# A change to a kernel

A Trainium2 kernel in raw Bass. Each change is traced through the code before it is run; then its result is given, and at the end why.

## The inputs

From the reference program:

~~~python
D_MODEL = 2048
BATCH = 1
SEQ = 256
DEPTH = 2
CHUNK = 64
Q_BLOCK = 128
HEAD_DIM = 128
N_HEADS = D_MODEL // HEAD_DIM
H_SB = N_HEADS // 3
H_FOX = N_HEADS // 3
H_DIFF = N_HEADS - H_SB - H_FOX
MIX_WIDTH = N_HEADS * HEAD_DIM
DIFF_HALF = HEAD_DIM // 2
N_IN = 3 * MIX_WIDTH + H_FOX
N_EXPERTS = 16
N_GROUPS = 4
EXPERTS_PER_GROUP = N_EXPERTS // N_GROUPS
TOP_K = 2
D_EXPERT = D_MODEL // 4
EPS = 1e-6
kernel_name = 'hybrid_diff_sb_fox_groupmoe_trunk'
_drawn_inputs = setup_inputs
def setup_inputs(seed: int = 0) -> dict:
    key = jax.random.key(seed)
    ks = jax.random.split(key, 24)
    f32 = jnp.float32
    nrm = lambda k, shape, sc: jax.random.normal(k, shape, f32) * sc
    gain = lambda k, shape: 1.0 + 0.02 * jax.random.normal(k, shape, f32)
    res_scale = (2.0 * DEPTH) ** -0.5
    return {
        'x': jax.random.normal(ks[0], (BATCH, SEQ, D_MODEL), f32),
        'attn_norm': gain(ks[1], (DEPTH, D_MODEL)),
        'w_in': nrm(ks[2], (DEPTH, D_MODEL, N_IN), D_MODEL ** -0.5),
        'b_forget': jax.random.uniform(ks[3], (DEPTH, H_FOX), f32, 1.0, 6.0),
        'qnorm_diff': gain(ks[4], (DEPTH, DIFF_HALF)),
        'knorm_diff': gain(ks[5], (DEPTH, DIFF_HALF)),
        'lam_q1': nrm(ks[6], (DEPTH, DIFF_HALF), 0.1),
        'lam_k1': nrm(ks[7], (DEPTH, DIFF_HALF), 0.1),
        'lam_q2': nrm(ks[8], (DEPTH, DIFF_HALF), 0.1),
        'lam_k2': nrm(ks[9], (DEPTH, DIFF_HALF), 0.1),
        'subln_diff': gain(ks[10], (DEPTH, HEAD_DIM)),
        'onorm_sb': gain(ks[11], (DEPTH, HEAD_DIM)),
        'qnorm_fox': gain(ks[12], (DEPTH, HEAD_DIM)),
        'knorm_fox': gain(ks[13], (DEPTH, HEAD_DIM)),
        'onorm_fox': gain(ks[14], (DEPTH, HEAD_DIM)),
        'w_out': nrm(ks[15], (DEPTH, MIX_WIDTH, D_MODEL), MIX_WIDTH ** -0.5 * res_scale),
        'ffn_norm': gain(ks[16], (DEPTH, D_MODEL)),
        'w_router': nrm(ks[17], (D_MODEL, N_EXPERTS), D_MODEL ** -0.5),
        'router_bias': nrm(ks[18], (N_EXPERTS,), 0.01),
        'w_gate': nrm(ks[19], (DEPTH, N_EXPERTS, D_MODEL, D_EXPERT), D_MODEL ** -0.5),
        'w_up': nrm(ks[20], (DEPTH, N_EXPERTS, D_MODEL, D_EXPERT), D_MODEL ** -0.5),
        'w_down': nrm(ks[21], (DEPTH, N_EXPERTS, D_EXPERT, D_MODEL), D_EXPERT ** -0.5 * res_scale),
    }
def setup_inputs(seed=0):
    import zlib
    import numpy as np
    out = dict(_drawn_inputs(seed))
    spreads = {}
    factors = {}
    for name, (base, spread) in spreads.items():
        noise = np.random.default_rng([zlib.crc32(name.encode()), seed]).standard_normal(out[name].shape)
        drawn = base * np.exp(spread * noise) if base else spread * noise
        out[name] = jnp.asarray(drawn.astype(out[name].dtype))
    for name, factor in factors.items():
        out[name] = (out[name] * factor).astype(out[name].dtype)
    return out
~~~

## The kernel

This version passes the check below. Parts that the changes do not touch are left out, as marked.

~~~python
from contextlib import ExitStack, contextmanager
import numpy as np
import concourse.bass as bass
from concourse import mybir
F32 = mybir.dt.float32
F32R = mybir.dt.float32r
I32 = mybir.dt.int32
U32 = mybir.dt.uint32
ALU = mybir.AluOpType
ACT = mybir.ActivationFunctionType
AX = mybir.AxisListType.X
P = 128
D, SEQ, DEPTH = 2048, 256, 2
NT = SEQ // P
NC = D // P
HD = 128
NH = D // HD
HB = HC = NH // 3
HA = NH - HB - HC
WIN = 3 * D
FPAD = HC + 1
# ... lines 22 to 28 stand in the diff
UNIT = 4 * COLS
HALF = UNIT // 2
PART = 2 * D * F // (P * UNIT)
IN_UNITS = WIN * D // (P * UNIT)
OUT_UNITS = D * D // (P * UNIT)
# ... lines 34 to 39 stand in the diff
QC = 3 * (HA + HB) * HD
KC, VC = QC + HC * HD, QC + 2 * HC * HD
HEADS = [(g, i) for i in range(HA) for g in "abc" if i < {"a": HA, "b": HB, "c": HC}[g]]
QKV = {"a": (QA, KA, VA), "b": (QB, KB, VB), "c": (QC, KC, VC)}
MIX = {"a": 0, "b": HA, "c": HA + HB}
HALVES_A = 4 * HA
NORMS = HALVES_A + 2 * HC
SPAN = P + SEQ
# ... lines 48 to 53 left out
    _at += _n
SMALL = _at
# ... lines 56 to 72 stand in the diff
    def put(name, v):
        t[:, CN[name][0]:CN[name][1]] = v
    put("ident", i == j)
    put("before", i < j)
    put("before2", i < j)
    put("ones", 1.0)
    put("upto", i <= j)
    put("after", i > j)
    q = np.concatenate([np.broadcast_to(i, (P, P)), np.broadcast_to(i + P, (P, SEQ))], 1)
# ... lines 82 to 88 stand in the diff
    return t
FIXED = {
# ... lines 91 to 112 left out
        self.layer = 0
# ... lines 114 to 119 left out
    def due(self, k, n=1):
        e = self.e
        self.n[k] = self.n.get(k, 0) + n
        if k in self.reg:
            if k not in self.base:
                self.base[k] = e.snap(self.reg[k])
            value = self.base[k] + self.n[k]
        else:
            a, b = FIXED[k]
            value = self.start.get(k, 0) + self.n[k] + self.layer * a
            if b:
                if "rounds" not in self.base:
                    self.base["rounds"] = e.snap(self.rounds)
                value = value + self.base["rounds"] * b
        return value
    def fence(self):
        self.e.sem_inc(self.sems["fence"], 1)
    def by(self, k, n):
        return self.due(k, n - self.n.get(k, 0))
    def ahead(self, k, n):
        value = self.due(k, n)
        self.n[k] -= n
        return value
# ... lines 143 to 149 left out
    def loop(self, cm):
        self.fence()
        self.settle()
        fixed = {k: n for k, n in self.n.items() if k not in self.reg}
        with cm as i:
            self.base.clear()
            yield i
            self.settle()
            now = {k: n for k, n in self.n.items() if k not in self.reg}
            assert all(n == fixed.get(k, 0) for k, n in now.items()), (fixed, now)
# ... lines 160 to 189 left out
def trunk(nc, x_in, in_units, forget_w, out_units, expert_units, norms, small_in, const_in, router_in,
          rows_dram, picks_dram, out):
    with ExitStack() as ctx:
        def sb(name, shape, dt=F32):
            return ctx.enter_context(nc.sbuf_tensor(name, shape, dt))
        def sem(name):
            return ctx.enter_context(nc.semaphore(name))
        bank = [ctx.enter_context(nc.psum_tensor(f"bank{i}", [P, COLS], F32)) for i in range(8)]
        x = sb("x", [P, NT, D])
        xh = sb("xh", [P, NC, SEQ], F32R)
        xl = sb("xl", [P, NC, SEQ], F32R)
        proj = sb("proj", [P, NT, WIN])
        rows = sb("rows", [P, NT, D])
        wide = sb("wide", [P, D])
        raw = sb("raw", [P, RAW, UNIT])
        wh = sb("wh", [P, CUT, HALF], F32R)
        wl = sb("wl", [P, CUT, HALF], F32R)
        const = sb("const", [P, CONST])
# ... lines 208 to 215 stand in the diff
        stat = sb("stat", [P, 3, NT, NORMS])
        soft = sb("soft", [P, 3, 4, 4])
        logf = sb("logf", [P, 3, NT, HC])
        dcum = sb("dcum", [P, NT, HC])
# ... lines 220 to 223 left out
        tok_at = sb("tok_at", [P, NE, 1], U32)
        put_at = sb("put_at", [P, NE, 1], U32)
        turned_qk = qkT[:, :, :, :].rearrange("p a b n -> p (a b n)")
        def table(at, width, form=None, **sizes):
# ... lines 228 to 233 left out
        slots = table(480, 4 * NE, "p (n k) -> p n k", k=4)
# ... lines 235 to 237 left out
        def cst(name):
            return const[:, CN[name][0]:CN[name][1]]
        def sml(name):
            return small[:, SM[name][0]:SM[name][1]]
        ident, after, upto = cst("ident"), cst("after"), cst("upto")
        before, ones = cst("before"), cst("ones")
        strict = const[:, CN["before"][0]:CN["before2"][1]]
        score = wide[:, 0:4 * SPAN].rearrange("p (a b n) -> p a b n", a=2, b=2)
# ... lines 246 to 262 stand in the diff
            S[f"scattered{i}"] = sem(f"scattered{i}")
        def tally(e, start=None, counted=(), tells=True):
            t = Tally(e, S, start, counted)
            t.again, t.tells = again[0:1, 0:1], tells
            return t
        block = ctx.enter_context(nc.Block())
        @block.sync
        def _(e):
            e.dma_start(const[:, :], const_in).then_inc(S["start_landed"], 16)
# ... lines 272 to 291 stand in the diff
            e.wait_ge(S["out_stored"], 16 * NT)
        @block.gpsimd
        def _(e):
            t_ = tally(e, start={"out_ready": 1},
                       counted=("xt_banked", "out_ready", "scattered0", "scattered1"))
            with t_.layers() as layer:
# ... lines 298 to 309 left out
                for t in range(NT):
                    e.dma_start(rows_dram[t * P:(t + 1) * P, :], rows[:, t, :]).then_inc(S["rows_stored"], 16)
                e.wait_ge(S["rows_stored"], t_.due("rows_stored", 16 * NT))
# ... lines 313 to 326 stand in the diff
                def freed(k):
                    e.wait_ge(S[f"scattered{k % 2}"], t_.due(f"scattered{k % 2}", 16))
                    t_.fence()
                    e.sem_inc(S["out_free"], 1)
                with t_.one_round():
                    e.wait_ge(S["tables_ready"], t_.due("tables_ready"))
                    t_.fence()
                    gather(0)
# ... lines 335 to 341 stand in the diff
                        if k >= 3:
# ... lines 343 to 346 left out
                for k in range(2 * NT):
                    e.dma_start(picked[k], picks_dram[k * P:(k + 1) * P, :])\
                        .then_inc(S[f"picks_landed{k // NT}"], 16)
# ... lines 350 to 363 stand in the diff
                act_(stat[:, 1, :, 0:n], stat[:, 0, :, 0:n], ACT.Ln).then_inc(S["act_done"], 1)
                e.wait_ge(S["act_done"], t_.due("act_done"))
                act_(stat[:, 1, :, 0:n], stat[:, 1, :, 0:n], ACT.Exp, scale=-0.5).then_inc(S["root_ready"], 1)
            def norm_rows():
# ... lines 368 to 370 left out
                for g in range(NC // 2):
                    e.wait_ge(S["t_banked"], t_.due("t_banked"))
                    act_(xh[:, 2 * g:2 * g + 2, :], bank[4 + g % 4][:, :].rearrange("p (c n) -> p c n", c=2),
                         ACT.Copy).then_inc(S["t_hi"], 1)
            e.wait_ge(S["start_landed"], 32)
            act_(rt[:, :, 0:NE], router_raw, ACT.Copy).then_inc(S["router_ready"], 1)
            e.wait_ge(S["router_ready"], 2)
            e.wait_ge(S["x_landed"], 16 * NT)
            with t_.layers():
# ... lines 380 to 474 left out
                for t in range(NT):
                    act_(proj[:, t, 0:D], rows[:, t, :], ACT.Square).then_inc(S["sq_ready"], 1)
                root(NH)
                for g in range(NC // 2):
                    e.wait_ge(S["t_banked"], t_.due("t_banked"))
                    for c in (2 * g, 2 * g + 1):
                        gain = sml("goa" if c < HA else "gob" if c < HA + HB else "goc")
                        last = act_(xh[:, c, :], bank[4 + g % 4][:, c % 2 * SEQ:(c % 2 + 1) * SEQ], ACT.Copy,
                                    scale=gain)
# ... lines 484 to 487 left out
                e.wait_ge(S["block_out"], t_.due("block_out", OUT_UNITS // RAW))
                e.wait_ge(S["x_ready"], t_.due("x_ready", NT))
                norm_rows()
                e.wait_ge(S["r_summed"], t_.due("r_summed"))
# ... lines 492 to 541 stand in the diff
                mm(out, xh[:, at, tok], rl, start=False, stop=False)
                return mm(out, xl[:, at, tok], rh, start=False, stop=stop)
            def turn_rows(product=None):
                for g in range(NC // 2):
                    if g >= 4:
                        e.wait_ge(S["t_lo"], t_.due("t_lo"))
                    for c in range(2):
                        for t in range(NT):
                            at = (2 * c + t) * P
# ... lines 551 to 630 left out
            def output(i):
                g, h = HEADS[i]
                b = i % 2
                at = QKV[g][2] + h * HD
# ... lines 635 to 641 left out
                for u in range(NT):
                    last = mm(bank[7][:, HD:2 * HD], wT[:, b, (1 + u) * P:(2 + u) * P],
                              proj[:, u, at:at + HD], start=(u == 0), stop=(u == 1))
                last.then_inc(S["o_banked"], 1)
# ... lines 646 to 668 stand in the diff
                    e.wait_ge(S["out_ready"], t_.due("out_ready"))
                    e.wait_ge(S["act_lo"], t_.due("act_lo"))
                e.wait_ge(S["lo_ready"], t_.due("lo_ready"))
                k = h // 2
# ... lines 673 to 686 stand in the diff
                    elif h < 2 * PART and not first:
# ... lines 688 to 697 stand in the diff
            with t_.layers():
# ... lines 699 to 703 left out
                few_columns(4, FPAD, fc, range(NC)).then_inc(S["f_banked"], 1)
# ... lines 705 to 742 left out
                with t_.one_round():
                    for k in range(NE):
                        e.wait_ge(S["chosen_ready"], t_.due("chosen_ready"))
                        for t in range(NT):
                            last = mm(bank[6][:, 4 * k:4 * k + 4], chosen[:, k % 2, t, :], info[:, t, k, :],
# ... lines 748 to 773 stand in the diff
                    for h in range(2 * RAW):
                        cut(h)
                        if h == 3 and behind is not None:
# ... lines 777 to 784 left out
                e.wait_ge(S["cut_free"], t_.due("cut_free", 2 * RAW * n))
# ... lines 786 to 788 left out
                e.wait_ge(S["block_out"], t_.due("block_out", n))
# ... lines 790 to 796 left out
                v.tensor_tensor(r, y, y, ALU.mult).then_inc(S["dve_done"], 1)
                e.wait_ge(S["dve_done"], t_.due("dve_done"))
                v.tensor_tensor(r, r, ms, ALU.mult).then_inc(S["dve_done"], 1)
                e.wait_ge(S["dve_done"], t_.due("dve_done"))
                v.tensor_scalar(r, r, -0.5, 1.5, ALU.mult, ALU.add).then_inc(S["dve_done"], 1)
                e.wait_ge(S["dve_done"], t_.due("dve_done"))
                v.tensor_tensor(r, r, y, ALU.mult).then_inc(S["dve_done"], 1)
                e.wait_ge(S["dve_done"], t_.due("dve_done"))
            def norm_rows():
# ... lines 806 to 817 left out
                for g in range(NC // 2):
                    e.wait_ge(S["t_hi"], t_.due("t_hi"))
                    k = slice(2 * g, 2 * g + 2)
                    v.tensor_tensor(xl[:, k, :], bank[4 + g % 4][:, :].rearrange("p (c n) -> p c n", c=2),
                                    xh[:, k, :].bitcast(F32), ALU.subtract).then_inc(S["t_lo"], 1)
# ... lines 823 to 828 left out
            v.tensor_tensor(rt[:, :, NE:2 * NE], router_raw, rt[:, :, 0:NE].bitcast(F32), ALU.subtract)\
# ... lines 830 to 840 stand in the diff
                e.wait_ge(S["small_landed"], t_.due("small_landed", 32))
                e.wait_ge(S["f_hi"], t_.due("f_hi"))
                v.tensor_tensor(fc[:, :, FPAD:], fcr[:, :, :], fc[:, :, 0:FPAD].bitcast(F32), ALU.subtract)\
# ... lines 844 to 849 left out
                for k in range(2):
                    ins = v.tensor_tensor_reduce(out=scratch, in0=vec[:, 2 * k, :], in1=vec[:, 2 * k + 1, :],
                                                 scale=1.0, scalar=0.0, op0=ALU.mult, op1=ALU.add,
                                                 accum_out=lam[:, k:k + 1])
                    if k == 0:
                        ins.then_inc(S["dve_done"], 1)
# ... lines 856 to 858 left out
                v.tensor_tensor(lam[:, 2:3], lam[:, 0:1], lam[:, 1:2], ALU.subtract).then_inc(S["dve_done"], 1)
# ... lines 860 to 922 left out
                        v.tensor_tensor(z, w, z, ALU.subtract).then_inc(S["dve_done"], 1)
# ... lines 924 to 933 left out
                            ins = v.scalar_tensor_tensor(out=score[:, b, k, :], in0=cst("ndist"), scalar=slope,
                                                         in1=bank[2 * b + k][:, 0:SPAN], op0=ALU.mult, op1=ALU.add)
# ... lines 936 to 971 left out
                def turned(i):
# ... lines 973 to 982 left out
                    v.tensor_tensor(wT[:, b, :], w, strict, ALU.mult).then_inc(S["aT_ready"], 1)
# ... lines 984 to 992 left out
                e.sem_inc(S["gain_free"], 1)
                for t in range(NT):
                    e.wait_ge(S["sq_ready"], t_.due("sq_ready"))
                    ins = v.tensor_reduce(stat[:, 0, t, 0:NH],
# ... lines 997 to 1002 stand in the diff
                for g in range(NC // 2):
# ... lines 1004 to 1011 left out
                def to_x(j, b):
# ... lines 1013 to 1015 left out
                    last.then_inc(S["block_out"], 1)
# ... lines 1017 to 1024 left out
                for t in range(NT):
                    ins = v.tensor_copy(route[:, 0, t, :], bank[t][:, NE:2 * NE])
# ... lines 1027 to 1032 left out
                v.tensor_scalar(R(0), R(0), 1.0, None, ALU.add).then_inc(S["dve_done"], 1)
# ... lines 1034 to 1042 left out
                v.tensor_tensor(pairs[:, :, 5:6], m[:, :, 2:3], m[:, :, 3:4], ALU.add).then_inc(S["dve_done"], 1)
                e.wait_ge(S["dve_done"], t_.due("dve_done"))
                v.tensor_reduce(few[:, 0, :], pairs[:, :, :], AX, ALU.max).then_inc(S["dve_done"], 1)
                e.wait_ge(S["dve_done"], t_.due("dve_done"))
                by = lambda k: few[:, k, :].rearrange("p (t g) -> p t g", t=NT)
                v.tensor_reduce(few[:, 1, 0:NT], by(0), AX, ALU.max).then_inc(S["dve_done"], 1)
                e.wait_ge(S["dve_done"], t_.due("dve_done"))
                v.tensor_tensor(by(2), by(0), over(few[:, 1, 0:NT], NG), ALU.is_ge).then_inc(S["dve_done"], 1)
                e.wait_ge(S["dve_done"], t_.due("dve_done"))
                v.tensor_tensor(few[:, 2, :], few[:, 2, :], cst("gcode"), ALU.mult).then_inc(S["dve_done"], 1)
                e.wait_ge(S["dve_done"], t_.due("dve_done"))
                v.tensor_reduce(few[:, 3, 0:NT], by(2), AX, ALU.max).then_inc(S["dve_done"], 1)
                e.wait_ge(S["dve_done"], t_.due("dve_done"))
                v.tensor_tensor(by(2), by(2), over(few[:, 3, 0:NT], NG), ALU.is_equal).then_inc(S["dve_done"], 1)
                e.wait_ge(S["dve_done"], t_.due("dve_done"))
                v.tensor_scalar(few[:, 2, :], few[:, 2, :], BIG, -BIG, ALU.mult, ALU.add).then_inc(S["dve_done"], 1)
                e.wait_ge(S["dve_done"], t_.due("dve_done"))
                v.tensor_tensor(G(2), G(1), over(few[:, 2, :], EG), ALU.add).then_inc(S["dve_done"], 1)
# ... lines 1061 to 1063 left out
                    v.tensor_reduce(few[:, 4, 0:NT], R(2), AX, ALU.max).then_inc(S["dve_done"], 1)
                    e.wait_ge(S["dve_done"], t_.due("dve_done"))
                    v.tensor_tensor(R(3), R(2), over(few[:, 4, 0:NT], NE), ALU.is_ge).then_inc(S["dve_done"], 1)
                    e.wait_ge(S["dve_done"], t_.due("dve_done"))
                    v.tensor_tensor(R(3), R(3), ecode, ALU.mult).then_inc(S["dve_done"], 1)
                    e.wait_ge(S["dve_done"], t_.due("dve_done"))
                    v.tensor_reduce(few[:, 5, 0:NT], R(3), AX, ALU.max).then_inc(S["dve_done"], 1)
                    e.wait_ge(S["dve_done"], t_.due("dve_done"))
                    v.tensor_tensor(R(k), R(3), over(few[:, 5, 0:NT], NE), ALU.is_equal).then_inc(S["dve_done"], 1)
# ... lines 1073 to 1079 left out
                v.tensor_tensor(R(6), R(0), R(7), ALU.mult).then_inc(S["dve_done"], 1)
                e.wait_ge(S["dve_done"], t_.due("dve_done"))
                v.tensor_reduce(few[:, 4, 0:NT], R(6), AX, ALU.add).then_inc(S["dve_done"], 1)
# ... lines 1083 to 1085 left out
                token = over(cst("token"), NE)
# ... lines 1087 to 1094 left out
                v.scalar_tensor_tensor(out=R(3),
                                       in0=bank[5][:, 0:NT * NE].rearrange("p (t n) -> p t n", t=NT),
                                       scalar=1.0, in1=R(7), op0=ALU.add, op1=ALU.mult).then_inc(S["dve_done"], 1)
                e.wait_ge(S["dve_done"], t_.due("dve_done"))
                v.tensor_copy(left[:, :], bank[5][:, NT * NE:(NT + 1) * NE])
                v.tensor_scalar(R(3), R(3), -1.0, None, ALU.add).then_inc(S["dve_done"], 1)
# ... lines 1101 to 1139 stand in the diff
                    e.wait_ge(S["dve_done"], t_.due("dve_done"))
                    v.tensor_reduce(more[0:1, 0:1], left[0:1, :], AX, ALU.max).then_inc(S["dve_done"], 1)
# ... lines 1142 to 1148 left out
                            last = v.tensor_scalar(chosen[:, k % 2, t, :], cst("slot"), route[:, 3, t, k:k + 1],
                                                   None, ALU.is_equal)
# ... lines 1151 to 1158 left out
                    for k, at in ((0, tok_at), (1, put_at)):
                        v.scalar_tensor_tensor(out=at[:, :, 0], in0=slots[:, :, k], scalar=-1.0,
# ... lines 1161 to 1178 stand in the diff
                        ins = v.tensor_tensor(x[:, t, :], x[:, t, :], picked[k * NT + t], ALU.add)
                    ins.then_inc(S["dve_done"], 1)
                    e.wait_ge(S["dve_done"], t_.due("dve_done"))
                e.sem_inc(S["x_ready"], NT)
# ... lines 1183 to 1203 left out
    def put(name, a):
        small[:, :, SM[name][0]:SM[name][1]] = a
# ... lines 1206 to 1231 left out
~~~

## The check

Each version is built for the chip and then run in the instruction-level simulator with its race detector on. The run must end, and the outputs must be finite and agree with the reference within bounds. A version can fail by a data race, a semaphore race, a deadlock, NaN or inf, wrong values, a read of memory that it has not written, or a refusal by the build. The simulator fills memory that was never written with NaN and refuses most reads of bytes that still belong to an earlier tile.

## Change 1, to the kernel above

~~~diff
--- before.py
+++ after.py
@@ -22,7 +22,8 @@
 NE, NG, F = 16, 4, D // 4
 EG = NE // NG
 EPS = 1e-6
-SLOTS = P
+SLOTS = P // 2
+STACK = 2 * SLOTS
 BIG = 1e30
 NOWHERE = 1048576.0
 COLS = 512
@@ -34,6 +35,7 @@
 EXP_UNITS = 3 * D * F // (P * UNIT)
 NBLOCKS = (IN_UNITS + OUT_UNITS) // 4
 RAW = 4
+DEEP = 8
 CUT = 4
 QA, KA, VA = 0, HA * HD, 2 * HA * HD
 QB, KB, VB = 3 * HA * HD, (3 * HA + HB) * HD, (3 * HA + 2 * HB) * HD
@@ -56,17 +58,18 @@
 CN = {}
 _at = 0
 for _name, _n in (("ident", P), ("before", P), ("ones", P), ("before2", P), ("upto", P), ("after", P),
-                  ("ndist", SPAN), ("causal", P), ("slot", P), ("token", NT), ("gcode", NT * NG),
+                  ("ndist", SPAN), ("causal", P), ("slot", P), ("fold", SLOTS), ("token", NT), ("gcode", NT * NG),
                   ("ecode", NT * NE), ("rbias", NE)):
     CN[_name] = (_at, _at + _n)
     _at += _n
 CONST = _at
-TURN = {False: {PART + 1: 0, PART + 3: 1, PART + 5: 2, PART + 7: 3}, True: {1: 0, 3: 1, 5: 2, 7: 3}}
-TURNED = {f: {h + CUT + 1: g for h, g in at.items()} for f, at in TURN.items()}
-SILU = PART + CUT - 1
-GATED = CUT - 1
-ACT_TURN = GATED + 1
-STORE = {2 * PART + CUT - 1: 0, 2 * PART + CUT + 1: 1, 2 * PART + CUT + 2: 2, 2 * PART + CUT + 3: 3}
+XT = {False: {PART + 4: 0, 2 * PART + 1: 1}, True: {2: 0, PART + 2: 1}}
+XT_MOVE = {f: {h + CUT + 1: g for h, g in at.items()} for f, at in XT.items()}
+GATE_OUT = PART + CUT - 1
+GATE_TURN = PART + 1
+UP_OUT = CUT - 1
+UP_TURN = 1
+STORE = {2 * PART + CUT - 1: 0, 2 * PART + CUT: 1, 2 * PART + CUT + 1: 2, 2 * PART + CUT + 2: 3}
 def shape_constants():
     t = np.zeros((P, CONST), np.float32)
     i, j = np.arange(P)[:, None], np.arange(P)[None, :]
@@ -82,7 +85,8 @@
     k = np.concatenate([np.arange(P), np.arange(SEQ)])[None, :]
     put("ndist", np.where(k // 64 <= q // 64, -np.abs(q - k), -BIG))
     put("causal", np.where(j <= i, 0.0, -BIG))
-    put("slot", j)
+    put("slot", j % SLOTS)
+    put("fold", i % SLOTS == np.arange(SLOTS)[None, :])
     put("token", np.arange(P)[:, None] + P * np.arange(NT)[None, :] + 1)
     put("gcode", np.tile(NG - np.arange(NG), NT)[None, :])
     put("ecode", np.tile(NE - np.arange(NE), NT)[None, :])
@@ -208,8 +212,7 @@
         small = sb("small", [P, SMALL])
         qkT = sb("qkT", [P, 2, 2, SEQ])
         wT = sb("wT", [P, 2, SPAN])
-        actTh = sb("actTh", [P, F // P, SLOTS], F32R)
-        actTl = sb("actTl", [P, F // P, SLOTS], F32R)
+        actT = sb("actT", [P, F // P, STACK], F32R)
         fc = sb("fc", [P, NC, 2 * FPAD], F32R)
         fcr = sb("fcr", [P, NC, FPAD])
         rt = sb("rt", [P, NC, 2 * NE], F32R)
@@ -246,17 +249,23 @@
         chosen = wide[:, 0:4 * P].rearrange("p (a t n) -> p a t n", a=2, t=NT)
         router_raw = rows[:, 0, 0:NC * NE].rearrange("p (c n) -> p c n", c=NC)
         spare = proj[:, :, :].rearrange("p t n -> p (t n)")
-        gathered = [spare[:, b * D:(b + 1) * D] for b in range(2)]
-        expert_out = [spare[:, (2 + b) * D:(3 + b) * D] for b in range(2)]
-        picked = gathered + expert_out
-        act_tmp = spare[:, 4 * D:4 * D + F]
-        act_rec = spare[:, 4 * D + F:4 * D + 2 * F]
-        act = spare[:, 4 * D + 2 * F:4 * D + 3 * F]
+        ring = [raw[:, j, :] for j in range(RAW)] + [spare[:, j * UNIT:(j + 1) * UNIT] for j in range(DEEP - RAW)]
+        gathered = [spare[0:SLOTS, (4 + b) * D:(5 + b) * D] for b in range(2)]
+        picked = [spare[:, k * D:(k + 1) * D] for k in range(2 * NT)]
+        expert_out = [rows[0:SLOTS, b, :] for b in range(2)]
+        lower = wide[0:SLOTS, :]
+        stacked = [xh[:, b * (NC // 2):(b + 1) * (NC // 2), :].rearrange("p c (k n) -> p (c k) n", n=STACK)
+                   for b in range(2)]
+        turned_w = wT[:, :, :].rearrange("p a n -> p (a n)")
+        wide_act = turned_w[:, 0:F]
+        gate_act = turned_w[:, F:F + 4 * SLOTS]
+        act = turned_qk[:, 592:592 + 4 * SLOTS]
         S = {n: sem(n) for n in (
             "start_landed x_landed out_stored router_ready hi_ready lo_ready cut_free block_out "
-            "xt_banked xt_hi xt_lo sig_exp act_ready act_banked act_hi act_lo sq_ready silu_ready out_ready out_free "
+            "xt_banked xt_hi xt_lo gate_out gate_turned up_out up_turned sig_exp act_ready act_hi act_lo lower_ready "
+            "sq_ready out_ready out_free proj_free "
             "act_done dve_done fence").split() + [k for k in FIXED if k not in ("cut_free", "block_out")]}
-        for i in range(RAW):
+        for i in range(DEEP):
             S[f"raw_landed{i}"] = sem(f"raw_landed{i}")
         for i in range(2):
             S[f"gather_landed{i}"] = sem(f"gather_landed{i}")
@@ -272,20 +281,22 @@
             e.dma_start(router_raw, router_in).then_inc(S["start_landed"], 16)
             for t in range(NT):
                 e.dma_start(x[:, t, :], x_in[t * P:(t + 1) * P, :]).then_inc(S["x_landed"], 16)
-            t_ = tally(e, counted=("lo_ready",))
-            def load(units, at):
-                for j in range(RAW):
-                    e.wait_ge(S["lo_ready"], t_.due("lo_ready", 2))
-                    e.dma_start(raw[:, j, :], units[bass.ds(at + j, 1)].rearrange("o p n -> (o p) n"))\
+            t_ = tally(e, counted=("lo_ready", "proj_free"))
+            def load(units, at, slots=RAW):
+                for j in range(slots):
+                    e.wait_ge(S["lo_ready"], t_.due("lo_ready", 2) + 2 * (DEEP - slots))
+                    e.dma_start(ring[j], units[bass.ds(at + j, 1)].rearrange("o p n -> (o p) n"))\
                         .then_inc(S[f"raw_landed{j}"], 16)
             with t_.layers() as layer:
                 with t_.loop(e.Fori(0, IN_UNITS // RAW)) as i:
                     load(in_units, layer * IN_UNITS + i * RAW)
                 with t_.loop(e.Fori(0, OUT_UNITS // RAW)) as i:
                     load(out_units, layer * OUT_UNITS + i * RAW)
+                e.wait_ge(S["proj_free"], t_.due("proj_free"))
+                t_.fence()
                 with t_.one_round():
-                    with t_.loop(e.Fori(0, NE * EXP_UNITS // RAW)) as i:
-                        load(expert_units, layer * (NE * EXP_UNITS) + i * RAW)
+                    with t_.loop(e.Fori(0, NE * EXP_UNITS // DEEP)) as i:
+                        load(expert_units, layer * (NE * EXP_UNITS) + i * DEEP, DEEP)
             e.wait_ge(S["x_ready"], NT * (2 * DEPTH + 1))
             for t in range(NT):
                 e.dma_start(out[t * P:(t + 1) * P, :], x[:, t, :]).then_inc(S["out_stored"], 16)
@@ -313,14 +324,14 @@
                 t_.fence()
                 def gather(k):
                     e.indirect_dma_start(gathered[k % 2], None, rows_dram[:, :],
-                                         bass.IndirectOffsetOnAxis(ap=tok_at[:, k % NE, :], axis=0),
+                                         bass.IndirectOffsetOnAxis(ap=tok_at[0:SLOTS, k % NE, :], axis=0),
                                          bounds_check=SEQ - 1, oob_is_err=False)\
                         .then_inc(S[f"gather_landed{k % 2}"], 16)
                 def scatter(k):
                     e.wait_ge(S["out_ready"], t_.due("out_ready"))
                     t_.fence()
                     e.indirect_dma_start(picks_dram[:, :],
-                                         bass.IndirectOffsetOnAxis(ap=put_at[:, k, :], axis=0),
+                                         bass.IndirectOffsetOnAxis(ap=put_at[0:SLOTS, k, :], axis=0),
                                          expert_out[k % 2], None,
                                          bounds_check=2 * SEQ - 1, oob_is_err=False)\
                         .then_inc(S[f"scattered{k % 2}"], 16)
@@ -335,7 +346,7 @@
                     gather(1)
                     for k in range(NE + 2):
                         if k < NE:
-                            e.wait_ge(S["xt_banked"], t_.due("xt_banked", 4))
+                            e.wait_ge(S["xt_banked"], t_.due("xt_banked", 2))
                             t_.fence()
                         if k + 2 < NE:
                             gather(k + 2)
@@ -350,14 +361,15 @@
         @block.scalar
         def _(e):
             act_ = nc.scalar.activation
-            t_ = tally(e, start={"block_out": 2}, counted=(
-                "cut_free", "block_out", "raw_landed0", "raw_landed1", "raw_landed2", "raw_landed3",
-                "xt_banked", "act_banked", "out_free", "act_done"))
-            def cut(h):
+            t_ = tally(e, start={"block_out": 2, "out_ready": 0}, counted=(
+                "cut_free", "block_out", *(f"raw_landed{j}" for j in range(DEEP)),
+                "xt_banked", "gate_turned", "act_ready", "out_ready", "act_done"))
+            def cut(h, slots=RAW, first=0):
+                j = (first + h // 2) % slots
                 if h % 2 == 0:
-                    e.wait_ge(S[f"raw_landed{h // 2 % RAW}"], t_.due(f"raw_landed{h // 2 % RAW}", 16))
+                    e.wait_ge(S[f"raw_landed{j}"], t_.due(f"raw_landed{j}", 16))
                 e.wait_ge(S["cut_free"], t_.due("cut_free"))
-                act_(wh[:, h % CUT, :], raw[:, h // 2 % RAW, h % 2 * HALF:(h % 2 + 1) * HALF], ACT.Copy)\
+                act_(wh[:, h % CUT, :], ring[j][:, h % 2 * HALF:(h % 2 + 1) * HALF], ACT.Copy)\
                     .then_inc(S["hi_ready"], 1)
             def root(n):
                 e.wait_ge(S["log_ready"], t_.due("log_ready"))
@@ -492,50 +504,64 @@
                 act_(route[:, 0, :, :], route[:, 0, :, :], ACT.Exp, scale=-1.0).then_inc(S["r_exp"], 1)
                 def rows_hi(b, g):
                     e.wait_ge(S["xt_banked"], t_.due("xt_banked"))
-                    act_(xh[:, 4 * g:4 * g + 4, b * P:(b + 1) * P],
-                         bank[6 + g % 2][:, :].rearrange("p (c n) -> p c n", c=4), ACT.Copy)\
-                        .then_inc(S["xt_hi"], 1)
+                    act_(stacked[b][:, 8 * g:8 * g + 8, 0:SLOTS],
+                         bank[7][:, :].rearrange("p (c n) -> p c n", n=SLOTS), ACT.Copy).then_inc(S["xt_hi"], 1)
+                def gate_out():
+                    act_(wide_act, bank[0][:, :], ACT.Copy).then_inc(S["gate_out"], 1)
+                def gate_exp():
+                    e.wait_ge(S["gate_turned"], t_.due("gate_turned"))
+                    act_(gate_act, bank[6][:, 0:4 * SLOTS], ACT.Exp, scale=-1.0).then_inc(S["sig_exp"], 1)
+                def up_out(k):
+                    act_(wide_act, bank[1][:, :], ACT.Copy,
+                         scale=slots[:, bass.ds(k, 1), 2:3].rearrange("p a b -> p (a b)"))\
+                        .then_inc(S["up_out"], 1)
                 def act_hi():
-                    e.wait_ge(S["act_banked"], t_.due("act_banked"))
-                    act_(actTh[:, :, :], bank[6][:, :].rearrange("p (c n) -> p c n", c=4), ACT.Copy)\
+                    e.wait_ge(S["act_ready"], t_.due("act_ready"))
+                    act_(actT[:, :, 0:SLOTS], act.rearrange("p (c n) -> p c n", n=SLOTS), ACT.Copy)\
                         .then_inc(S["act_hi"], 1)
-                def store(b, k):
+                def store(k):
                     if k == 0:
-                        e.wait_ge(S["out_free"], t_.due("out_free"))
-                    ins = act_(expert_out[b][:, k * COLS:(k + 1) * COLS], bank[2 + k][:, :], ACT.Copy)
-                    if k == 3:
-                        ins.then_inc(S["out_ready"], 1)
-                def step(b, first=False, last=False):
+                        e.wait_ge(S["out_ready"], t_.due("out_ready"))
+                    act_(lower[:, k * COLS:(k + 1) * COLS], bank[2 + k][SLOTS:STACK, :], ACT.Copy)\
+                        .then_inc(S["lower_ready"], 1)
+                def step(b, k, first=False, last=False):
+                    at = 0 if first or b == 1 else 4
                     for h in range((2 if first else 3) * PART):
-                        cut(h)
-                        if h == PART and not first:
+                        cut(h, DEEP, at)
+                        if h == UP_OUT and not first:
+                            up_out(k - 1)
+                        if h == UP_OUT + 2 and not first:
                             act_hi()
-                        if h == SILU:
-                            act_(act_tmp, bank[0][:, :], ACT.Exp, scale=-1.0).then_inc(S["sig_exp"], 1)
-                        if h in TURNED[first] and not last:
-                            rows_hi(1 - b, TURNED[first][h])
+                        if h == GATE_OUT:
+                            gate_out()
+                        if h == GATE_OUT + 2:
+                            gate_exp()
+                        if h in XT_MOVE[first] and not last:
+                            rows_hi(1 - b, XT_MOVE[first][h])
                         if h in STORE and not first:
-                            store(1 - b, STORE[h])
+                            store(STORE[h])
                 with t_.one_round():
-                    for g in range(4):
+                    for g in range(2):
                         rows_hi(0, g)
-                    step(0, first=True)
-                    with t_.loop(e.Fori(0, NE // 2 - 1)):
-                        step(1)
-                        step(0)
-                    step(1, last=True)
+                    step(0, 0, first=True)
+                    with t_.loop(e.Fori(0, NE // 2 - 1)) as i:
+                        step(1, i * 2 + 1)
+                        step(0, i * 2 + 2)
+                    step(1, NE - 1, last=True)
                     for h in range(PART):
-                        cut(h)
-                        if h == GATED:
+                        cut(h, DEEP, 4)
+                        if h == UP_OUT:
+                            up_out(NE - 1)
+                        if h == UP_OUT + 2:
                             act_hi()
                     e.wait_ge(S["cut_free"], t_.ahead("cut_free", CUT))
                     for k in range(4):
-                        store(1, k)
+                        store(k)
         @block.tensor
         def _(e):
             mm = nc.tensor.matmul
-            t_ = tally(e, start={"lo_ready": 2 * RAW},
-                       counted=("lo_ready", "block_out", "xt_lo", "act_ready", "act_lo", "out_ready", "silu_ready",
+            t_ = tally(e, start={"lo_ready": 2 * DEEP},
+                       counted=("lo_ready", "block_out", "xt_lo", "gate_out", "up_out", "act_lo", "out_ready",
                                 "gather_landed0", "gather_landed1"))
             def three(out, at, tok, rh, rl, start, stop):
                 mm(out, xh[:, at, tok], rh, start=start, stop=False)
@@ -646,23 +672,26 @@
             def turn_gathered(b, g):
                 if g == 0:
                     e.wait_ge(S[f"gather_landed{b}"], t_.due(f"gather_landed{b}", 16))
-                if g >= 2:
-                    e.wait_ge(S["xt_lo"], t_.due("xt_lo"))
-                for c in range(4):
-                    at = (4 * g + c) * P
-                    last = e.transpose(bank[6 + g % 2][:, c * P:(c + 1) * P], gathered[b][:, at:at + P], ident)
+                e.wait_ge(S["xt_lo"], t_.due("xt_lo"))
+                for c in range(8):
+                    at = (8 * g + c) * P
+                    last = e.transpose(bank[7][:, c * SLOTS:(c + 1) * SLOTS], gathered[b][:, at:at + P],
+                                       ident[0:SLOTS, 0:SLOTS])
                 last.then_inc(S["xt_banked"], 1)
-            def turn_act():
-                e.wait_ge(S["act_ready"], t_.due("act_ready"))
+            def turn_act(at, out, turned):
+                e.wait_ge(S[out], t_.due(out))
                 for k in range(F // P):
-                    last = e.transpose(bank[6][:, k * P:(k + 1) * P], act[:, k * P:(k + 1) * P], ident)
-                last.then_inc(S["act_banked"], 1)
+                    last = mm(bank[6][:, at + k * SLOTS:at + (k + 1) * SLOTS], wide_act[:, k * P:(k + 1) * P],
+                              cst("fold"), start=True, stop=True)
+                last.then_inc(S[turned], 1)
             def up_half(b, m, h):
                 e.wait_ge(S["lo_ready"], t_.due("lo_ready"))
                 for c in range(2):
                     k = slice(c * COLS, (c + 1) * COLS)
-                    last = three(bank[m][:, :], 2 * h + c, slice(b * P, (b + 1) * P), wh[:, h % CUT, k],
-                                 wl[:, h % CUT, k], h + c == 0, h == PART - 1 and c == 1)
+                    mm(bank[m][:, :], stacked[b][:, 2 * h + c, :], wh[:, h % CUT, k], start=(h + c == 0),
+                       stop=False)
+                    last = mm(bank[m][:, :], stacked[b][:, 2 * h + c, :], wl[:, h % CUT, k], start=False,
+                              stop=(h == PART - 1 and c == 1))
                 last.then_inc(S["cut_free"], 1)
             def down_half(h):
                 if h == 0:
@@ -673,14 +702,10 @@
                 for c in range(2):
                     r = slice(c * COLS, (c + 1) * COLS)
                     o = bank[2 + 2 * (h % 2) + c][:, :]
-                    mm(o, actTh[:, k, :], wh[:, h % CUT, r], start=(k == 0), stop=False)
-                    mm(o, actTh[:, k, :], wl[:, h % CUT, r], start=False, stop=False)
-                    last = mm(o, actTl[:, k, :], wh[:, h % CUT, r], start=False, stop=(k == 3))
+                    mm(o, actT[:, k, :], wh[:, h % CUT, r], start=(k == 0), stop=False)
+                    last = mm(o, actT[:, k, :], wl[:, h % CUT, r], start=False, stop=(k == 3))
                 last.then_inc(S["cut_free"], 1)
             def step(b, first=False, last=False):
-                e.wait_ge(S["xt_lo"], t_.due("xt_lo", 2))
-                if not first:
-                    e.wait_ge(S["silu_ready"], t_.due("silu_ready"))
                 for h in range((2 if first else 3) * PART):
                     if h < PART:
                         up_half(b, 0, h)
@@ -688,10 +713,14 @@
                         down_half(h - PART)
                     else:
                         up_half(b, 1, h % PART)
-                    if h == ACT_TURN and not first:
-                        turn_act()
-                    if h in TURN[first] and not last:
-                        turn_gathered(1 - b, TURN[first][h])
+                    if h == UP_TURN and not first:
+                        turn_act(4 * SLOTS, "up_out", "up_turned")
+                    if h == GATE_TURN:
+                        turn_act(0, "gate_out", "gate_turned")
+                    if h in XT[first] and not last:
+                        turn_gathered(1 - b, XT[first][h])
+                if not last:
+                    e.wait_ge(S["xt_lo"], t_.ahead("xt_lo", 1))
             e.sem_inc(S["cut_free"], CUT)
             e.wait_ge(S["start_landed"], 32)
             e.wait_ge(S["router_ready"], 2)
@@ -748,26 +777,27 @@
                                       start=(t == 0), stop=(t == NT - 1))
                         last.then_inc(S["slot_banked"], 1)
                     e.wait_ge(S["tables_ready"], t_.due("tables_ready"))
-                    for g in range(4):
+                    for g in range(2):
                         turn_gathered(0, g)
+                    e.wait_ge(S["xt_lo"], t_.ahead("xt_lo", 1))
                     step(0, first=True)
                     with t_.loop(e.Fori(0, NE // 2 - 1)):
                         step(1)
                         step(0)
                     step(1, last=True)
-                    e.wait_ge(S["silu_ready"], t_.due("silu_ready"))
-                    turn_act()
+                    turn_act(4 * SLOTS, "up_out", "up_turned")
                     for h in range(PART):
                         down_half(h)
         @block.vector
         def _(e):
             v = nc.vector
             t_ = tally(e, start={"cut_free": CUT, "block_out": 2}, tells=False,
-                       counted=("hi_ready", "sq_ready", "silu_ready", "xt_hi", "sig_exp", "act_hi", "act_banked",
-                                "dve_done"))
-            def cut(h):
+                       counted=("hi_ready", "sq_ready", "xt_hi", "sig_exp", "act_hi", "up_turned", "lower_ready",
+                                "out_free", "dve_done"))
+            def cut(h, slots=RAW, first=0):
                 e.wait_ge(S["hi_ready"], t_.due("hi_ready"))
-                v.tensor_tensor(wl[:, h % CUT, :], raw[:, h // 2 % RAW, h % 2 * HALF:(h % 2 + 1) * HALF],
+                v.tensor_tensor(wl[:, h % CUT, :],
+                                ring[(first + h // 2) % slots][:, h % 2 * HALF:(h % 2 + 1) * HALF],
                                 wh[:, h % CUT, :].bitcast(F32), ALU.subtract).then_inc(S["lo_ready"], 1)
             def blocks(n, empty, summed=None):
                 def one(behind):
@@ -830,11 +860,12 @@
                 .then_inc(S["router_ready"], 1)
             e.wait_ge(S["router_ready"], 2)
             e.wait_ge(S["x_landed"], 16 * NT)
-            e.sem_inc(S["lo_ready"], 2 * RAW)
+            e.sem_inc(S["lo_ready"], 2 * DEEP)
             e.sem_inc(S["block_out"], 2)
             e.sem_inc(S["x_ready"], NT)
             e.sem_inc(S["again_read"], 4)
             e.sem_inc(S["out_ready"], 1)
+            e.sem_inc(S["xt_lo"], 1)
             e.sem_inc(S["out_free"], 2)
             with t_.layers():
                 norm_rows()
@@ -997,6 +1028,7 @@
                                           proj[:, t, 0:D].rearrange("p (h n) -> p h n", n=HD), AX, ALU.add)
                 ins.then_inc(S["dve_done"], 1)
                 e.wait_ge(S["dve_done"], t_.due("dve_done"))
+                e.sem_inc(S["proj_free"], 1)
                 refine(NH, {HD: (0, NH)})
                 for t in range(NT):
                     scaled_heads(rows[:, t, :], stat[:, 2, t, 0:NH], NH).then_inc(S["mix_scaled"], 1)
@@ -1101,39 +1133,53 @@
                 e.wait_ge(S["dve_done"], t_.due("dve_done"))
                 def rows_lo(b, g):
                     e.wait_ge(S["xt_hi"], t_.due("xt_hi"))
-                    k, n = slice(4 * g, 4 * g + 4), slice(b * P, (b + 1) * P)
-                    v.tensor_tensor(xl[:, k, n], bank[6 + g % 2][:, :].rearrange("p (c n) -> p c n", c=4),
-                                    xh[:, k, n].bitcast(F32), ALU.subtract).then_inc(S["xt_lo"], 1)
-                def gated(k):
-                    e.wait_ge(S["silu_ready"], t_.due("silu_ready"))
-                    v.scalar_tensor_tensor(out=act, in0=act_tmp, scalar=slots[:, bass.ds(k, 1), 2:3]
-                                           .rearrange("p a b -> p (a b)"), in1=bank[1][:, :],
-                                           op0=ALU.mult, op1=ALU.mult).then_inc(S["act_ready"], 1)
+                    k = slice(8 * g, 8 * g + 8)
+                    v.tensor_tensor(stacked[b][:, k, SLOTS:STACK], bank[7][:, :].rearrange("p (c n) -> p c n", n=SLOTS),
+                                    stacked[b][:, k, 0:SLOTS].bitcast(F32), ALU.subtract).then_inc(S["xt_lo"], 1)
+                def gate_plus():
+                    e.wait_ge(S["sig_exp"], t_.due("sig_exp"))
+                    v.tensor_scalar(gate_act, gate_act, 1.0, None, ALU.add).then_inc(S["dve_done"], 1)
+                def gate_inverse():
+                    e.wait_ge(S["dve_done"], t_.due("dve_done"))
+                    v.reciprocal(gate_act, gate_act).then_inc(S["dve_done"], 1)
+                def gate_silu():
+                    e.wait_ge(S["dve_done"], t_.due("dve_done"))
+                    v.tensor_tensor(gate_act, bank[6][:, 0:4 * SLOTS], gate_act, ALU.mult).then_inc(S["dve_done"], 1)
+                def gated():
+                    e.wait_ge(S["dve_done"], t_.due("dve_done"))
+                    e.wait_ge(S["up_turned"], t_.due("up_turned"))
+                    v.tensor_tensor(act, gate_act, bank[6][:, 4 * SLOTS:8 * SLOTS], ALU.mult)\
+                        .then_inc(S["act_ready"], 1)
                 def act_lo():
                     e.wait_ge(S["act_hi"], t_.due("act_hi"))
-                    v.tensor_tensor(actTl[:, :, :], bank[6][:, :].rearrange("p (c n) -> p c n", c=4),
-                                    actTh[:, :, :].bitcast(F32), ALU.subtract).then_inc(S["act_lo"], 1)
-                def step(b, k, first=False, last=False):
+                    v.tensor_tensor(actT[:, :, SLOTS:STACK], act.rearrange("p (c n) -> p c n", n=SLOTS),
+                                    actT[:, :, 0:SLOTS].bitcast(F32), ALU.subtract).then_inc(S["act_lo"], 1)
+                def store(b, k):
+                    if k == 0:
+                        e.wait_ge(S["out_free"], t_.due("out_free"))
+                    c = slice(k * COLS, (k + 1) * COLS)
+                    e.wait_ge(S["lower_ready"], t_.due("lower_ready"))
+                    ins = v.tensor_tensor(expert_out[b][:, c], bank[2 + k][0:SLOTS, :], lower[:, c], ALU.add)
+                    if k == 3:
+                        ins.then_inc(S["out_ready"], 1)
+                def step(b, first=False, last=False):
+                    at = 0 if first or b == 1 else 4
                     for h in range((2 if first else 3) * PART):
-                        cut(h)
-                        if h == GATED and not first:
-                            gated(k - 1)
-                        if h == PART and not first:
+                        cut(h, DEEP, at)
+                        if h == UP_OUT + 1 and not first:
+                            gated()
+                        if h == UP_OUT + 3 and not first:
                             act_lo()
-                        if h == SILU + 1:
-                            e.wait_ge(S["sig_exp"], t_.due("sig_exp"))
-                            v.tensor_scalar(act_tmp, act_tmp, 1.0, None, ALU.add).then_inc(S["dve_done"], 1)
-                        if h == SILU + 2:
-                            e.wait_ge(S["dve_done"], t_.due("dve_done"))
-                            v.reciprocal(act_rec[:, 0:F // 2], act_tmp[:, 0:F // 2])
-                        if h == SILU + 3:
-                            v.reciprocal(act_rec[:, F // 2:F], act_tmp[:, F // 2:F]).then_inc(S["dve_done"], 1)
-                        if h == SILU + 4:
-                            e.wait_ge(S["dve_done"], t_.due("dve_done"))
-                            v.tensor_tensor(act_tmp, bank[0][:, :], act_rec, ALU.mult)\
-                                .then_inc(S["silu_ready"], 1)
-                        if h in TURNED[first] and not last:
-                            rows_lo(1 - b, TURNED[first][h])
+                        if h == GATE_OUT + 3:
+                            gate_plus()
+                        if h == GATE_OUT + 4:
+                            gate_inverse()
+                        if h == GATE_OUT + 4 if first else h == GATE_OUT + 5:
+                            gate_silu()
+                        if h in XT_MOVE[first] and not last:
+                            rows_lo(1 - b, XT_MOVE[first][h])
+                        if h - 1 in STORE and not first:
+                            store(1 - b, STORE[h - 1])
                 with t_.one_round():
                     e.wait_ge(S["again_read"], t_.due("again_read", 4))
                     v.tensor_scalar(left[:, :], left[:, :], -float(SLOTS), None, ALU.add).then_inc(S["dve_done"], 1)
@@ -1161,18 +1207,21 @@
                                                in1=pick[:, 0, :], op0=ALU.add, op1=ALU.add)
                     v.tensor_scalar(R(3), R(3), -float(SLOTS), None, ALU.add).then_inc(S["tables_ready"], 1)
                     e.wait_ge(S["tables_ready"], t_.due("tables_ready"))
-                    for g in range(4):
+                    for g in range(2):
                         rows_lo(0, g)
-                    step(0, 0, first=True)
-                    with t_.loop(e.Fori(0, NE // 2 - 1)) as i:
-                        step(1, i * 2 + 1)
-                        step(0, i * 2 + 2)
-                    step(1, NE - 1, last=True)
+                    step(0, first=True)
+                    with t_.loop(e.Fori(0, NE // 2 - 1)):
+                        step(1)
+                        step(0)
+                    step(1, last=True)
                     for h in range(PART):
-                        cut(h)
-                        if h == GATED:
-                            gated(NE - 1)
+                        cut(h, DEEP, 4)
+                        if h == UP_OUT + 1:
+                            gated()
+                        if h == UP_OUT + 3:
                             act_lo()
+                    for k in range(4):
+                        store(1, k)
                 for k in range(2):
                     e.wait_ge(S[f"picks_landed{k}"], t_.due(f"picks_landed{k}", 16 * NT))
                     for t in range(NT):
~~~

### Trace

1. The diff in order.
   - `SLOTS` becomes 64, `STACK` 128 and `DEEP` 8.
   - The constants gain `fold` and a folded `slot`. The schedule dicts change.
   - `actTh`/`actTl` become `actT`.
   - The views are re-cut: `ring`, `gathered`, `picked`, `expert_out`, `lower`, `stacked`, `wide_act`, `gate_act`, `act`.
   - Semaphores are added: `gate_out`, `gate_turned`, `up_out`, `up_turned`, `lower_ready`, `proj_free` and `raw_landed4..7`.
   - Sync: `load` takes `slots`, and a `proj_free` wait precedes the expert loads.
   - GpSimd: 64-row gather and scatter, and 2 turns of `xt_banked`.
   - Scalar: `cut` over the ring, `gate_out`, `gate_exp`, `up_out`, and `store` into `lower`.
   - Tensor: stacked matmuls with two products, a folding `turn_act`, and turns in bank 7.
   - Vector: cuts, gating on turned data, `store` adds, initial increments, and `proj_free`.

2. Shapes. `proj` holds 2*6144 = 12288 columns per partition. UNIT is 2048, so `ring[4..7]` covers `spare` 0:8192 and `gathered` covers 8192:12288. These are disjoint. `stacked[b]` is 8 chunks of 256, regrouped as 16 of 128, so 64 high and 64 low columns per chunk. `wT` has 2*384 = 768 columns, exactly F + 4*64. `act` ends at 848 of 1024 in `turned_qk`; the tables between 544 and 592 are partly in omitted lines. `actT` replaces two tiles of its size, while `const` gains 64 columns, so space shrinks.

3. Does the fold do the right sum? `wide_act` is [128 rows, 512]; `mm(..., wide_act chunk, cst("fold"))` gives chunk.T @ fold, [128, 64], adding rows i and i+64. Rows 0:64 come from high tokens and 64:128 from low tokens, so the sum is the full gate. Scaling up by `slots[..., 2:3]` per row before folding needs rows i and i+64 to carry the same weight; `slot` is j % 64, so both table rows match the same token. This holds.

4. Can `wide_act` be rewritten by `gate_out` while the PE reads it for up? Scalar's up write is at h=3 and the gate write at h = 8+3 = 11 when PART = 2*2048*512/(128*2048) = 8. Between them `act_hi` at h=5 waits `act_ready`, which vector raises only after `up_turned`. That closes it. In the other direction, `gate_exp` waits `gate_turned` before the next up write.

5. Bank 7: `turn_gathered` waits `xt_lo`, with one initial increment, so each turn follows the previous subtract. `lower` is written after `out_ready` of the preceding expert, and vector's add waits `lower_ready` per quarter. Scalar reads partitions 64:128 while vector reads 0:64, after the increment. No conflict appears.

6. Now the unit ring. Sync counts from 0: `e.wait_ge(S["lo_ready"], t_.due("lo_ready", 2) + 2 * (DEEP - slots))`. Vector gives `e.sem_inc(S["lo_ready"], 2 * DEEP)` = 16, then 2 per cut unit. With u units cut, loading unit m needs:
   - slots 4: 2(m+1)+8 <= 16+2u, so u >= m-3. The slot last held unit m-4, so this is exact.
   - slots 8: 2(m+1) <= 16+2u, so u >= m-7. The slot must last have held unit m-8.

7. First trips, layer 0. IN_UNITS = 6144*2048/262144 = 48 and OUT_UNITS = 16. Unit 0 needs 10 <= 16 and passes. Unit 4 needs 18, which is one unit cut. Unit 63, the last output unit, goes to `raw` slot 3 and needs 2*64+8 = 136, so u >= 60.

8. The phase change. Expert unit 0 is m=64 and goes to `ring[0]`, which is `raw[:, 0, :]`. Its wait value is 2*65 = 130, and 136 was already reached, so it adds nothing. Slot 0 holds output unit 60 (60 % 4 = 0). At `lo_ready` = 136, units 0 to 59 are cut and unit 60 need not be. Is the old occupant protected elsewhere?

9. The candidate guard is `e.wait_ge(S["proj_free"], t_.due("proj_free"))`. Vector raises it after the `tensor_reduce` of the squares, before `refine` and before the output product's cuts. Unit 60 needs those later cuts, so `proj_free` is already reached then and says nothing about slots 0 to 3. It protects `proj` only. `t_.fence()` is sync's own `sem_inc` on `fence`.

10. Could entering `one_round()` hold sync until vector has finished the output product? Its body is omitted. In the printed code gpsimd and tensor wait `tables_ready` themselves inside it, and the `proj_free` wait ahead of it would be redundant if entry waited on vector's round. No printed line supplies the guard.

11. The following loads: m=65, 66, 67 need 132, 134, 136, all satisfied at 136. So four expert DMAs go into slots 0 to 3 as soon as unit 63 is issued. Slots 0 to 3 hold units 60 to 63, whose readers are scalar's `act_(wh..., ring[j]...)` and vector's `tensor_tensor(wl..., ring...)`. Unit 67 also writes slot 3 while unit 63's DMA may still be landing; the Trainium skill on DMA engines says two DMAs, even on one queue, are not ordered in their writes without a completion wait. m=68 needs 138 and goes to `ring[4]`, which is fine.

12. Middle and end. Within the experts, unit m+8 follows unit m by the exact count. From deep to shallow in the next layer, the wait u >= m-3 is stricter than needed. Only the shallow to deep change is short, by four units, and it recurs in layer 1. Raising the initial count from 8 to 16 is what makes these waits loose.

13. Weighing. The geometry, the folding and the bank handovers close. The entry to the expert loads lets DMA writes into `raw` slots run unordered with the reads of output units 60 to 63, on a schedule where sync is always ahead. The race detector should report that before wrong values are compared. The remaining doubt is the unseen entry of `one_round`. The forecast is a data race on `raw`.

Verdict before the run: it fails with a data race (chance of passing: 21 in 100).

### Result

The version failed with a data race.

~~~text
RaceCondition: Single-core race (core 0)
WRITE(raw) without proper synchronization with prior op READ(raw) which is DVE instruction #386, but this WRITE is only synchronized with DVE instructions through #385. The current op is SDMA packets on HWDGE queue of SP (qSPDynamicHW) engines 0,1,2,3,4,5,6,7,8,9,10,11,12,13,14,15 (#68 on engine 0).
Prior Instruction I-5730 : DVE TensorTensor wait:S[hi_ready]>=R[DVE_tmp_5727] out=[dt.float32r@wl_set:[[4096, 128], [1, 1024]]] in=[dt.float32@raw_set:[[8192, 128], [1, 1024]], dt.float32@wh_set:[[4096, 128], [1, 1024]]] op=AluOpType.subtract  update:S[lo_ready]++1
Current Instruction I-211 :  SP DMACopy out=[dt.float32@raw_set:[[8192, 128], [1, 2048]], R64[SP_bcreg0_lo:SP_bcreg0_hi]] in=[dt.float32@in_expert_units_set:R[SP_tmp_209][[2048, 128], [1, 2048]], R64[SP_bcreg0_lo:SP_bcreg0_hi]] queue=qSPDynamicHW mode=Copy oob_is_err=True cce_op=AluOpType.bypass single_packet=False ant_dge_precooked=True  update:S[raw_landed0]+=16
~~~

## Trying a fix

Step 11 found this fault: I-211, signalling raw_landed0, is expert unit 0 overwriting slot 0, and DVE #386 (I-5730) is a cut still reading `raw`. Sync must see all 64 shallow units cut, 16 + 128 = 144, once before the deep loop.

~~~diff
--- before.py
+++ after.py
@@ -294,4 +294,5 @@
                     load(out_units, layer * OUT_UNITS + i * RAW)
                 e.wait_ge(S["proj_free"], t_.due("proj_free"))
+                e.wait_ge(S["lo_ready"], t_.ahead("lo_ready", 2 * DEEP))
                 t_.fence()
                 with t_.one_round():
~~~

At 64 loads the tally is 128, so `ahead` asks for 144, which vector reaches with the last cut of unit 63. Those cuts need no expert unit, so no deadlock follows, and the tally is unchanged for the deep loop. Scalar's reads come before through `hi_ready`. The doubt is a second fault in the 64-slot expert path, which the run never reached, or in left-out lines that use the re-cut views. Chance of passing: 77 in 100.

The patched version deadlocked.

~~~text
DeadlockException: Deadlock detected!
simulate(): machine quiescent with 7 timeline(s) still parked — deadlock:
  Core 0: DVE waits for ACT, ACT waits for PE, PE waits for DVE.
  The program has branches, so an instruction said to be still to come may never run.
  Core 0: DVE is stuck at I-6698 (TensorTensor, kernel.py:800): hi_ready (Sem104) is 508 and must be >= 509. ACT I-823 (Activation, kernel.py:373) adds 1 on each pass of its loop, and ACT is stuck in that loop at I-2315; 135 more instructions would add to it.
  Core 0: ACT is stuck at I-2315 (Activation, kernel.py:373): cut_free (Sem106) is 508 and must be >= 509. PE I-2489 (Matmult, kernel.py:570) adds 1 on each pass of its loop, and PE is stuck in that loop at I-4594; 127 more instructions would add to it.
[cut]
~~~

### A second try, on top of the first

The first fault is gone: the run passes the shallow-to-deep change and shows a second fault that it hid. 128 shallow halves plus 384 expert halves make 512. At `hi_ready` 508, four tail cuts are done; `cut_free` 508 is 4 plus 504, so PE has freed no tail half. ACT's cut 4 needs 509, hence `down_half(0)`, which waits for `act_lo`. The change put `gated` after DVE's cut 4, `act_hi` after ACT's cut 5 and `act_lo` after cut 6, all behind that need. PE's own line is cut from the message, but it likely waits for `act_lo`. In `step`, eight up halves precede the down halves, so the late places serve there. In the tail only CUT = 4 cuts may precede the handover: all belong at `UP_OUT`, on both engines.

~~~diff
--- before.py
+++ after.py
@@ -554,5 +554,4 @@
                         if h == UP_OUT:
                             up_out(NE - 1)
-                        if h == UP_OUT + 2:
                             act_hi()
                     e.wait_ge(S["cut_free"], t_.ahead("cut_free", CUT))
@@ -1218,7 +1217,6 @@
                     for h in range(PART):
                         cut(h, DEEP, 4)
-                        if h == UP_OUT + 1:
+                        if h == UP_OUT:
                             gated()
-                        if h == UP_OUT + 3:
                             act_lo()
                     for k in range(4):
~~~

After cut 3 the chain `up_out`, `up_turned`, `act_ready`, `act_hi`, `act_lo` needs no freed tail half, so `down_half(0)` can raise `cut_free` to 509. Counts per semaphore stay the same. At that point PE has finished all 504 earlier halves, so `actT` and bank 1 are free to use. What remains unproved is the last stores, the picks and the second layer, which neither run reached. Chance of passing: 80 in 100.

The patched version passed the check.

The run confirms both repairs together; the tail hunks had no run alone, and no chip ran the patched version. Both faults are cured, with slightly more order than needed. "Sync must see all 64 shallow units cut" overstates it for the first loads: unit 64 needs 138, and only unit 67 needs 144. The early start of units 64 to 66 is given up. PE's line was cut from the message, so its wait for `act_lo` is inferred from `down_half` and from the words "PE waits for DVE".

## Why change 1 failed

The rule that decides the race comes from the message: a write must be ordered after the earlier reads of the bytes that it replaces. Before the change one depth served every phase: a start of `2 * RAW` against `t_.due("lo_ready", 2)` gave u >= m-3 at every load, phase changes included.

A chip would be harmed too: by the Trainium skill's page on DMA engines only the issuing sequencer waits, so expert data can replace weights not yet cut (not run).

The second fault's rule is that a handover which a consumer needs before it frees its first buffer must stand within the first CUT cuts. Before the change `gated`, `act_hi` and `act_lo` all stood at `GATED`, after cut 3, in the tail.

The trace in hindsight. Steps 6 to 8 decided the race, and they hold. Step 10 rested on the left-out body of `one_round`, and the message settles that no guard stood on that path. Step 11's overlap of unit 67 with unit 63's landing is the same fault, not named by the message, and is gone with the wait of 144.

The trace missed the deadlock in the tail, which showed once the race was cured. Step 4 checked only the middle steps, where eight `up_half` calls free the slots first. It did not follow the tail, where `down_half(0)` comes first. Step 13's claim that the bank handovers close is therefore false for the tail.

To carry over. When a ring changes depth between phases, compute for the first trip of the new phase which unit each slot really last held, and check that the largest count awaited up to that issue covers the last read of that unit. Then trace the tail by itself: a handover placed for the middle steps may come too late there.
